# A change to a kernel

A Trainium2 kernel in Tile. Each change is traced through the code before it is run; then its result is given, and at the end why.

## The inputs

From the reference program:

~~~python
D_MODEL = 1024
BATCH = 1
SEQ = 512
DEPTH = 2
DEC_BATCH = 8
DEC_SEQ = 8
PAST_LEN = 2048
PAGE_SIZE = 128
RET_HEADS = 8
RET_DK = 64
RET_DV = 128
RET_CHUNK = 128
SWA_HEADS = 8
SWA_KV_HEADS = 2
SWA_GROUP = SWA_HEADS // SWA_KV_HEADS
SWA_HD = 64
WINDOW = 128
MEM_HEADS = 4
MEM_HD = 128
N_MEM = 256
D_FF = 4 * D_MODEL
ROPE_THETA = 10000.0
LN_EPS = 1e-5
GN_EPS = 1e-5
ALPHA = (2 * DEPTH) ** 0.25
BETA = (8 * DEPTH) ** -0.25
RET_QK_W = RET_HEADS * RET_DK
RET_V_W = RET_HEADS * RET_DV
SWA_Q_W = SWA_HEADS * SWA_HD
SWA_KV_W = SWA_KV_HEADS * SWA_HD
MEM_W = MEM_HEADS * MEM_HD
IN_WIDTHS = (RET_QK_W, RET_QK_W, RET_V_W, RET_V_W, SWA_Q_W, SWA_KV_W, SWA_KV_W, MEM_W, D_MODEL, D_MODEL, D_MODEL)
IN_IS_VALUE = (False, False, True, False, False, False, True, False, False, False, False)
IN_W = sum(IN_WIDTHS)
IN_OFFSETS = [int(o) for o in np.cumsum(IN_WIDTHS)[:-1]]
kernel_name = 'hybrid_retention_sinkswa_memxattn_step'
F32 = jnp.float32
~~~

The reference program's inputs, by name, type and shape:

~~~text
x_prompt: float32 [1, 512, 1024]
x_sample: float32 [8, 8, 1024]
state_ret: float32 [2, 8, 8, 64, 128]
cache_swa_k: float32 [2, 8, 128, 2, 64]
cache_swa_v: float32 [2, 8, 128, 2, 64]
cache_mem_k: float32 [2, 8, 256, 4, 128]
cache_mem_v: float32 [2, 8, 256, 4, 128]
mem_prompt: float32 [1, 256, 1024]
w_in: float32 [2, 1024, 7424]
w_br_ret: float32 [2, 1024, 1024]
w_br_swa: float32 [2, 512, 1024]
w_br_mem: float32 [2, 512, 1024]
w_out: float32 [2, 1024, 1024]
w_mem_kv: float32 [2, 1024, 1024]
attn_sinks: float32 [2, 8]
ret_gn_g: float32 [2, 8, 128]
ln1_g: float32 [2, 1024]
ln1_b: float32 [2, 1024]
w_up: float32 [2, 1024, 4096]
w_down: float32 [2, 4096, 1024]
ln2_g: float32 [2, 1024]
ln2_b: float32 [2, 1024]
~~~

## The kernel

This version passes the check below. Parts that the changes do not touch are left out, as marked.

~~~python
import numpy as np
import concourse.bass as bass
import concourse.bacc as bacc
import concourse.tile as tile
from concourse import mybir
from concourse.bass_utils import run_bass_kernel_spmd
F32 = mybir.dt.float32
F32R = mybir.dt.float32r
I32 = mybir.dt.int32
AF = mybir.ActivationFunctionType
ALU = mybir.AluOpType
AX = mybir.AxisListType
PSUM = bass.MemoryType.PSUM
DRAM = bass.MemoryType.DRAM
P = 128
D = 1024
SEQ = 512
DEPTH = 2
# ... lines 19 to 23 left out
NG = {"A": 288, "B": 288}
OFF = {"A": 0, "B": 288}
POFF = {"A": 32, "B": 0}
SOFF = {"A": 0, "B": 256}
# ... lines 28 to 34 stand in the diff
EARLY = 0.4
EARLY_PE = -0.8
LEAD = 13.0
FAR = 11.0
# ... lines 39 to 45 left out
N_T = 38
# ... lines 47 to 49 left out
COLS = dict(zip(
    ("rq", "rk", "rv", "rg", "sq", "sk", "sv", "mq", "gr", "gs", "gm"),
    (0, 512, 1024, 2048, 3072, 3584, 3712, 3840, 4352, 5376, 6400)))
def head_perm():
    n = np.arange(64)
    q, r = n // 32, n % 32
    return np.where(r < 16, q * 16 + r, 32 + q * 16 + (r - 16))
def gammas():
# ... lines 58 to 66 stand in the diff
    o += [("wo", m) for m in range(8)]
    o += [("up", m) for m in range(8)] + [("dh", 0, j) for j in ORDER_DH]
    for q in range(2, 8):
        for j in range(2):
# ... lines 71 to 75 left out
def pack_weights(w_in, w_br_ret, w_br_swa, w_br_mem, w_out, w_mem_kv, w_up, w_down):
# ... lines 77 to 86 left out
    for l in range(DEPTH):
        wb_swa = w_br_swa[l][swa_rows]
        for u, key in enumerate(order):
            k, m = key[0], key[1]
            if k in ("rq", "rk"):
                c = COLS[k] + np.concatenate([(2 * m) * 64 + perm, (2 * m + 1) * 64 + perm])
                v = full(w_in[l], c)
            elif k == "sq":
                c = COLS[k] + np.concatenate([m * 64 + perm, (4 + m) * 64 + perm])
                v = full(w_in[l], c)
            elif k == "sk":
# ... lines 98 to 138 left out
def make_consts():
# ... lines 140 to 157 left out
    rc = np.zeros((4, P, 512), np.float32)
# ... lines 159 to 193 left out
    off, parts, o = {}, [], 0
# ... lines 195 to 236 left out
class Clock:
# ... lines 238 to 240 left out
        self.mem = {}
# ... lines 242 to 245 left out
    def span(ap):
        step, rows = ap.ap[0]
        lo, p0 = ap.offset % step, ap.offset // step
        return lo, lo + sum((n - 1) * abs(st) for st, n in ap.ap[1:]) + 1, p0, p0 + rows
    def last(self, ap, kinds, eng=None):
        lo, hi, p0, p1 = self.span(ap)
# ... lines 252 to 256 left out
    def note(self, ap, kind, end, eng):
        lo, hi, p0, p1 = self.span(ap)
# ... lines 259 to 323 left out
class Pe(tuple):
    pass
class Filler:
# ... lines 327 to 332 left out
    def add(self, gen, lane=0):
        self.gens.append([gen, self.clock.now, lane])
        self.gens.sort(key=lambda r: r[2])
    def later(self, fn, wait, *aps):
        self.late.append((self.t + wait, fn, aps))
# ... lines 338 to 340 left out
        for _, f, _ in due:
# ... lines 342 to 369 left out
        return all(rec[0] is not gen for rec in self.gens)
    def push(self, gen):
        self.step(next(rec for rec in self.gens if rec[0] is gen))
    def finish(self, gen):
        for rec in list(self.gens):
            while rec[0] is gen and rec in self.gens:
                self.step(rec)
    def drain(self):
        self.flush()
        while self.gens:
            busy = set()
            for rec in list(self.gens):
                if rec[2] in busy:
                    continue
                busy.add(rec[2])
                self.step(rec)
class Builder:
    def __init__(self, nc, tc, I, O, coff, pools):
        self.tc, self.I, self.O, self.coff = tc, I, O, coff
        self.clock = Clock()
        self.nc = Engines(nc, self.clock)
        self.sb, self.ps, self.dr = pools
        self.n = 0
        self.fill = Filler(self.clock)
# ... lines 394 to 400 left out
        self.live = {}
        self.between = iter(())
        self.fill.tick = self.tick
    def tile(self, shape, dt=F32, tag="T", bufs=None):
        self.n += 1
        if bufs is None:
            tag, bufs = "T", N_T
        return self.sb.tile(shape, dt, tag=tag, name=f"{tag}{self.n}", bufs=bufs)
    def dram(self, shape, dt=F32):
        self.n += 1
        return self.dr.tile(shape, dt, tag=f"d{self.n}", name=f"d{self.n}", bufs=1)
# ... lines 412 to 420 left out
    def u(self, n=288):
        return self.tile([P, 288], tag="u", bufs=7)[:, :n]
    def tt(self):
        return self.tile([P, 288], tag="t", bufs=4)
    def small(self, n, tag):
# ... lines 426 to 430 left out
        ps = self.bank("a")
        for _ in range(WARM):
# ... lines 433 to 451 left out
        return getattr(self.nc, min(choices, key=lambda x: max(c.te[x[0]], t) + x[1])[0])
# ... lines 453 to 455 left out
    def rounded(self, hi, src):
        n = src.free_size()
        e = self.soonest((("scalar", 0.094 + n / 1200.0), ("vector", 0.2 + n / 1920.0)), src)
        (e.copy if e is self.nc.scalar else e.tensor_copy)(hi, src)
    def split_into(self, hi, lo, src, flexible=False):
# ... lines 461 to 464 left out
        self.nc.vector.tensor_tensor(lo, src, hi.bitcast(F32), ALU.subtract)
# ... lines 466 to 470 left out
    def split(self, i):
        u, k, b = self.items[i]
        if b is not None:
# ... lines 474 to 476 left out
        raw = self.raw.pop(u)
        hi = self.tile([P, 8, P], F32R)
        lo = self.tile([P, 8, P], F32R)
        if self.use[i] - self.fill.t > FAR and k[1] not in ("bs", "br") and u > 15 \
                and (k[1] != "dh" or k[2] == 0):
            self.nc.scalar.copy(hi, raw)
            self.nc.scalar.activation(lo, raw, AF.Copy, scale=-1.0)
            self.nc.gpsimd.dma_start(lo, raw, accum_op=ALU.add)
        else:
            self.split_into(hi, lo, raw, True)
        self.w[i] = (hi, lo)
        self.live[i] = 2
    def block(self, u, b):
        V = self.nc.vector
        key, far = self.items[self.split_next][1], self.use[self.split_next] - self.fill.t
        ra, rb = self.raw[u - 1], self.raw[u]
        if b == 1:
            sa, sb = self.tile([P, 8, P]), self.tile([P, 4, P], tag=("s", "rc")[u // 2 % 2], bufs=1)
            self.raw[u, "s"] = sa, sb
            V.tensor_tensor(sa.rearrange("p (e s) c -> p e s c", e=2), ra.rearrange("p (e s) c -> p e s c", e=2),
                            rb[:, 0:4].unsqueeze(1).to_broadcast([P, 2, 4, P]), ALU.add)
            V.tensor_tensor(sb, sa[:, 4:8], ra[:, 0:4], ALU.add)
        elif b > 1:
            sa, sb = self.raw[u, "s"]
        if b == 6:
            V.tensor_tensor(rb[:, 0:4], sb, rb[:, 4:8], ALU.add)
        src = (ra[:, 0:4], b and sb, b and sa[:, 0:4], b and sa[:, 4:8], rb[:, 4:8], ra[:, 4:8], rb[:, 0:4])[b] \
# ... lines 504 to 506 left out
        if b == 5 and key[1:3] == ("ua", 7) or b in (0, 4, 5) and key[1] == "xa" and far > FAR_BLOCK:
# ... lines 508 to 511 left out
        if b == 6:
            del self.raw[u - 1], self.raw[u], self.raw[u, "s"]
        return w[:, 0:4], w[:, 4:8]
    def tick(self):
# ... lines 516 to 518 left out
        if sum(self.live.values()) + (2 if self.items[i][2] is None else 1) > 2 * self.cap:
# ... lines 520 to 525 left out
    def feed(self):
        while self.dma_next <= min(self.items[self.split_next][0] + 2, DEPTH * UNITS - 1):
# ... lines 528 to 531 left out
    def run(self, steps, cap=3):
        self.cap = cap
        last = {}
        for i, (units, *_) in enumerate(steps):
            for u in units:
                last[u] = i
        for i, (units, fn, tick) in enumerate(steps):
            while units and self.split_next <= max(units):
                self.feed()
            fn()
            for u in units:
                if last[u] == i:
                    self.live.pop(u, None)
                    self.w.pop(u, None)
            if tick:
                self.fill.advance(tick)
    def gemm(self, ps, u, slots, xs, first=True, late="w"):
        hi, lo = self.w[u]
# ... lines 550 to 559 left out
    def mstep(self, u, g, X, evac, slots=range(8), tag="g", late="w"):
# ... lines 561 to 567 left out
    def both(self, u, X, evac, slots=range(8), tags="gg", late="w"):
        return [self.mstep(u, g, X, evac, slots, tag, late) for g, tag in zip("AB", tags)]
    def pair_steps(self, key, XT, evac, xbank="a"):
        V, S = self.nc.vector, self.nc.scalar
        st = {}
        def step(b, fn):
            it = self.item[key, b]
            def go():
                z = fn()
                self.gemm(z[0], it, range(4), lambda i: XT[b](i), z[1])
                z[2]()
            return ([it], go, 6 * mm_us(288))
        def bank(k, tag):
            st[k] = self.bank(tag)[:, :288]
            return st[k]
        def sub(k, a, b):
            st[k] = self.u()
            V.tensor_tensor(st[k], a, b, ALU.subtract)
        def e0():
            st["s1"] = self.u()
            S.copy(st["s1"], st["z"])
        def e1():
            sub("w", st.pop("v"), st.pop("s1"))
        def e2():
            sub("v7", st["w"], st["x"])
        def e3():
            sub("o", st.pop("v7"), st["y"])
            evac(1, "B", st.pop("o"))
        def e4():
            evac(0, "A", st.pop("z"))
        def e5():
            sub("o", st["w"], st.pop("x"))
            evac(1, "A", st.pop("o"))
        def e6():
            sub("o", st.pop("y"), st.pop("w"))
            evac(0, "B", st.pop("o"))
        return [step(0, lambda: (bank("z", "g"), True, e0)), step(1, lambda: (bank("v", "g"), True, e1)),
                step(2, lambda: (bank("x", xbank), True, e2)), step(3, lambda: (bank("y", "a"), True, e3)),
                step(4, lambda: (st["z"], False, e4)), step(5, lambda: (st["x"], False, e5)),
                step(6, lambda: (st["y"], False, e6))]
    def sums(self, parts, T):
        V, S = self.nc.vector, self.nc.scalar
        for h in range(2):
            b11, b21, b12, b22 = parts(h)
            yield (b11, b21, b12, b22)
            r = [self.tile([P, 4, 288]) for _ in range(2)]
            t = [[self.tile([P, 4, 288], F32R) for _ in range(2)] for _ in range(2)]
            V.tensor_tensor(r[0][:, 2:4], b22, b12, ALU.subtract)
            V.tensor_tensor(r[0][:, 0:2], b11, b12, ALU.subtract)
            V.tensor_tensor(r[1][:, 0:2], r[0][:, 2:4], b11, ALU.add)
            V.tensor_tensor(r[1][:, 2:4], r[1][:, 0:2], b21, ALU.subtract)
            T.append(t)
            for i in range(2):
                yield (r[i],)
                S.copy(t[i][0], r[i])
                yield (t[i][0],)
                V.tensor_tensor(t[i][1], r[i], t[i][0].bitcast(F32), ALU.subtract)
# ... lines 625 to 632 left out
        return {g: self.tile([P, 4, NG[g]], dt) for g in "AB"}
    def feat_tiles(self, nt):
        r = {}
        for g in "AB":
            r[g] = {"h": [], "l": []}
            for k in "hl":
                for j in range(nt):
                    r[g][k].append(self.tile([P, 4, NG[g]], F32R))
        return r
    def load_x(self, X):
# ... lines 643 to 653 left out
        def split():
            for i in range(4):
# ... lines 656 to 661 left out
                lo = self.tile([P, 4, NG[g]], F32R)
# ... lines 663 to 676 left out
    def start(self):
        M = self.M = {}
        mem = [self.tile([P, 4, 256]) for _ in range(2)]
# ... lines 680 to 684 left out
        parts = []
# ... lines 686 to 718 left out
        i = self.tile([P, n], I32, tag="gn", bufs=2)
        a = self.tile([P, n], F32, tag="gn", bufs=2)
        V.tensor_scalar(i, v.bitcast(I32), 1, None, ALU.logical_shift_right)
        V.tensor_scalar(out.bitcast(I32), i, -1.0, float(0x5F3759DF), ALU.mult, ALU.add)
        for _ in range(3):
# ... lines 724 to 726 left out
    def norm_ev(self, g, y, l, gi, eps, out, scale=None, bias=1.0):
        nc = self.nc
        V, S, T, G = nc.vector, nc.scalar, nc.tensor, nc.gpsimd
        n = NG[g]
        st = {}
        def gb(q):
            return self.par[:, l, gi + q:gi + q + 1], self.par[:, l, gi + 8 + q:gi + 9 + q]
        def mean(ps, src):
# ... lines 735 to 739 left out
            hi, lo = (self.tt()[:, :n].bitcast(F32R) for _ in range(2))
# ... lines 741 to 752 left out
        def half():
            c = st.pop("c")
            V.tensor_tensor(y[0], y[0], c.unsqueeze(1).to_broadcast([P, 4, n]), ALU.subtract)
            sq = self.tile([P, 4, n])
# ... lines 757 to 836 left out
        def ev(m, ps):
# ... lines 838 to 854 left out
            if m == 4:
                st["s2"] = self.tile([P, 512], tag={"A": "s", "B": "rc"}[g], bufs=1)[:, :n]
# ... lines 857 to 859 left out
            elif m > 4:
                sq = self.u(n)
                S.activation(sq, yt, AF.Square)
                if m == 7:
                    self.fill.finish(st["half"])
                if m == 7:
                    self.fill.flush()
                    self.pick(sq, st["s2"]).tensor_tensor(st["s2"], st["s2"], sq, ALU.add)
                    st["last"] = last()
                    self.fill.add(st["last"], 0)
                else:
                    self.fill.later(lambda: self.pick(sq, st["s2"], bias=bias).tensor_tensor(st["s2"], st["s2"], sq, ALU.add),
                                    2.0, sq)
        ev.st = st
# ... lines 874 to 877 left out
    def rope_evac(self, ps, out, o, n):
        V = self.nc.vector
        sh = self.u(n)
        V.stream_shuffle(sh, ps, SHUF)
# ... lines 882 to 888 stand in the diff
        g = gammas()
        h0 = 2 * p
        rc = self.tile([P, 512], tag="rc", bufs=1)
        nc.gpsimd.dma_start(rc, self.I["rc"][p])
        s0 = self.tile([P, 2, 512])
        nc.gpsimd.dma_start(s0, self.I["s0"][l, :, h0:h0 + 2, :])
        st = self.small(18, "rst")
        q, k = qk[:, 0], qk[:, 1]
        qp, kp = q[:, 32:544], k[:, 32:544]
        yield Pe((qk, rv, rvs))
# ... lines 899 to 901 left out
        self.split_into(v2[:64, 0], v2[:64, 1], rvs)
        S.copy(v2[64:], v2[:64])
        vz = [self.tile([P, 2, 4, P], F32R) for _ in range(2)]
# ... lines 905 to 911 left out
        for e in range(2):
            r = slice(e * 64, e * 64 + 64)
            for c in range(4):
                cs = slice(c * P, (c + 1) * P)
                T.matmul(pq[e][:, cs], lhsT=kp[r, cs], rhs=qp[r, cs], start=True, stop=True)
        yield (pq[0], rc)
        V.tensor_tensor(Pt[:, 0], pq[0].rearrange("p (c i) -> p c i", c=4),
                        rc[:, 0:P].unsqueeze(1).to_broadcast([P, 4, P]), ALU.mult)
        yield Pe((pq[1],))
# ... lines 921 to 924 left out
        for c in range(4):
            cs = slice(c * P, (c + 1) * P)
# ... lines 927 to 984 left out
        ps = [self.bank("a"), self.bank("a")]
# ... lines 986 to 993 left out
        nc.gpsimd.dma_start(self.O["state_s"][l, :, h0:h0 + 2, :], s0)
        yield Pe((s, Pt, kq[:, 1]))
        po = [self.bank("a"), self.bank("a")]
        for c in range(4):
            for e in range(2):
                o = po[e][:, c * P:(c + 1) * P]
                T.matmul(o, lhsT=Pt[:, e, c, :], rhs=rv[:, c, e * P:(e + 1) * P], start=True, stop=(c == 0))
                if c:
                    r = slice(e * 64, e * 64 + 64)
                    T.matmul(o, lhsT=kq[r, 1, c * P:(c + 1) * P], rhs=s[r, c - 1, :], start=False, stop=True)
        yield (po[0], po[1])
        bst = self.small(54, "bst")
        blocks = [po[e][:, c * P:(c + 1) * P] for c in range(4) for e in range(2)] + [so[:, 0:P]]
        for i, b in enumerate(blocks):
# ... lines 1008 to 1011 left out
        ve = self.small(9, "rve")
        V.tensor_scalar(ve, st.rearrange("p (i two) -> p i two", two=2)[:, :, 1], EPS, None, ALU.add)
        r = self.small(9, "rr")
        self.rsqrt(r, ve, 9)
        V.tensor_scalar(r, r, 0.5, None, ALU.mult)
        gn = self.tile([P, 2, 4, P])
        gs = self.u(P)
        nb = self.small(9, "rnb")
        V.scalar_tensor_tensor(nb, st.rearrange("p (i two) -> p i two", two=2)[:, :, 0], -1.0, r, ALU.mult, ALU.mult)
        yield (nb,)
        for i, b in enumerate(blocks):
            dst = gn[:, i % 2, i // 2, :] if i < 8 else gs
            if i % 2:
                V.tensor_scalar(dst, b, st[:, 2 * i:2 * i + 1], r[:, i:i + 1], ALU.subtract, ALU.mult)
# ... lines 1026 to 1032 stand in the diff
        T.transpose(pt[:, 0:P], gs, ident)
        ps = [self.bank("a"), self.bank("a")]
        for e in range(2):
            for c in range(4):
                T.transpose(ps[e][:, c * P:(c + 1) * P], gn[:, e, c, :], ident)
        m = h0 % 4
        for e in range(2):
            yield (ps[e],)
            V.scalar_tensor_tensor(wt[:, e, 32:544], ps[e], gg[:, e:e + 1], sg[:, e, 32:544], ALU.mult, ALU.mult)
# ... lines 1042 to 1056 stand in the diff
        m = self.small(8, "m1")
        es = self.small(8, "m2")
        den = self.small(8, "m3")
        for i, t in enumerate(sb):
            V.tensor_reduce(m[:, i * ng:(i + 1) * ng], t, AX.X, ALU.max)
            yield (m,)
        k = ng * len(sb)
# ... lines 1064 to 1068 left out
        for i, t in enumerate(sb):
# ... lines 1070 to 1077 left out
        for i, t in enumerate(sb):
            for j in range(ng):
                V.tensor_scalar(t[:, j], t[:, j], den[:, i * ng + j:i * ng + j + 1], None, ALU.mult)
            yield Pe((t,))
    def hi_lo(self, hi, lo, src):
        self.nc.scalar.copy(hi, src)
        yield (hi,)
        self.nc.vector.tensor_tensor(lo, src, hi.bitcast(F32), ALU.subtract)
    def swa_prompt(self, l, c, sq, sk, sv, SW):
        nc = self.nc
        V, S, T = nc.vector, nc.scalar, nc.tensor
# ... lines 1089 to 1095 left out
        sb = [self.tile([P, 4, w]) for _ in range(2)]
        if c:
            qs = self.tile([P, 2, 4, P], F32R)
            kt = self.tile([P, 2, 2, 256], F32R)
# ... lines 1100 to 1147 left out
        ps = self.bank("a")
# ... lines 1149 to 1153 left out
        st = self.tile([P, 2, 4, P], F32R)
        yield from self.hi_lo(st[:, 0], st[:, 1], ps.rearrange("p (i q) -> p i q", i=4))
        nc.gpsimd.dma_start(SW[:, :, :, OFF[g] + a:OFF[g] + a + P], st)
    def swa_sample(self, l, sq, sk, svs, SW):
        nc = self.nc
        V, S, T = nc.vector, nc.scalar, nc.tensor
# ... lines 1160 to 1164 left out
        sb = self.tile([P, 4, 160])
# ... lines 1166 to 1180 left out
        for kv in range(2):
            yield (pss[kv],)
            V.scalar_tensor_tensor(sb[:, 2 * kv:2 * kv + 2, :], pss[kv][:, :320].rearrange("p (f k) -> p f k", f=2),
                                   0.125, self.c("sm").unsqueeze(1).to_broadcast([P, 2, 160]), ALU.mult, ALU.add)
        del pss
        yield from self.softmax_swa([sb], 4, self.par[:, l, 48:52])
        pc = self.tile([P, 4, P])
        pn = self.tile([64, 2, P])
        ps = self.bank("a")
        p2 = self.bank("a")
        for j in range(4):
            T.transpose(ps[:, j * P:(j + 1) * P], sb[:, j, 0:P], ident)
            T.transpose(p2[:32, j * P:(j + 1) * P], sb[:, j, P:160], ident)
# ... lines 1194 to 1198 left out
        del ps, p2
        yield Pe((pc, pn, vc))
        for f in range(2):
            po = self.bank("a")
            fr = slice(f * 32, f * 32 + 32)
            for kv in range(2):
                d = slice(kv * 64, kv * 64 + 64)
                T.matmul(po[d, 0:P], lhsT=svs[fr, d], rhs=pn[fr, kv, :], start=True, stop=False,
# ... lines 1207 to 1210 left out
                             start=False, stop=(b4 == 3))
            yield (po,)
            o = po[:, 0:P].rearrange("p (b g t) -> p g b t", b=4, g=4)
            g = "AB"[f]
# ... lines 1215 to 1221 stand in the diff
        sc = 128.0 ** -0.5
        m = self.small(4, "mm")
        den = self.small(4, "md")
        q = self.tile([P, 2, 512], F32R)
        for i, g in enumerate("AB"):
            src, hi = mq[g][:, h, POFF[g]:POFF[g] + 256], q[:, 0, i * 256:(i + 1) * 256]
# ... lines 1228 to 1230 left out
        yield Pe((q, mk[1]))
        pss = [self.bank("a"), self.bank("a")]
        for c in range(4):
            for i, (a, b) in enumerate(((0, 0), (0, 1), (1, 0))):
                T.matmul(pss[c // 2][:, c % 2 * 256:(c % 2 + 1) * 256], lhsT=q[:, a, c * P:(c + 1) * P],
                         rhs=mk[b][:, h, :], start=(i == 0), stop=(i == 2))
        del q
        p = self.tile([P, 4, 256])
        for cp in range(2):
            yield (pss[cp],)
            V.tensor_reduce(m[:, 2 * cp:2 * cp + 2], pss[cp].rearrange("p (i k) -> p i k", i=2), AX.X, ALU.max)
# ... lines 1242 to 1248 left out
        del pss
        V.reciprocal(den, den)
        for c in range(4):
            V.tensor_scalar(p[:, c], p[:, c], den[:, c:c + 1], None, ALU.mult)
        yield Pe((p,))
        pss = [self.bank("a"), self.bank("a")]
        for kb in range(2):
# ... lines 1256 to 1263 stand in the diff
            self.rounded(pT[0][:, kb], pss[kb])
            yield (pT[0][:, kb],)
            V.tensor_tensor(pT[1][:, kb], pss[kb], pT[0][:, kb].bitcast(F32), ALU.subtract)
        del pss
        yield Pe((pT[1], mv[1]))
        ps = self.bank("a")
        for kb in range(2):
            for i, (a, b) in enumerate(((0, 0), (0, 1), (1, 0))):
# ... lines 1272 to 1286 stand in the diff
        V, S, T = nc.vector, nc.scalar, nc.tensor
        ident = self.c("ident")
        sc = 128.0 ** -0.5
        mm = self.c("mm").rearrange("p (b c) -> p b c", b=4)
        g = "AB"[f]
        cs = slice(SOFF[g], SOFF[g] + 32)
        qz = self.tile([P, 4, 4, 32])
        for b in range(4):
            V.tensor_tensor(qz[:, b], mq[g][:, :, cs],
                            mm[:, b].unsqueeze(1).to_broadcast([P, 4, 32]), ALU.mult)
        vt = []
        ps = self.bank("a")
        for b in range(4):
            yield Pe((kt[b], qz))
# ... lines 1301 to 1306 stand in the diff
        p = self.u(256)
        yield (ps,)
        V.tensor_reduce(m, ps[:, 0:256], AX.X, ALU.max)
        V.tensor_scalar(m, m, -sc, None, ALU.mult)
        yield (m,)
        S.activation(p, ps[:, 0:256], AF.Exp, bias=m, scale=sc, accum_out=den)
        yield Pe((p,))
        V.reciprocal(den, den)
        ps = self.bank("a")
# ... lines 1316 to 1325 left out
        for b in range(4):
            yield Pe((vt[b], pz))
# ... lines 1328 to 1332 left out
        o = self.u(P)
        yield (po,)
        V.tensor_scalar(o, po[:, 0:P], den, None, ALU.mult)
        yield Pe((o,))
# ... lines 1337 to 1344 stand in the diff
        ident = self.c("ident")
        uid = {k: self.item[(l,) + k, None] for k in unit_order() if k[0] not in ("ua", "ub", "xa", "xb")}
        M = self.M
        if l:
            self.fill.finish(self.memory)
        mk = self.tile([P, 4, 256])
        mv = self.tile([P, 2, 512])
        mkd = self.dram([P, 4, 256])
        mvd = self.dram([P, 2, 512])
        if l == 0:
            self.xs = self.dram([P, 8, TOK])
        steps = []
        def mk_ev(m, ps):
            S.copy(mk[:, m, :], ps)
        def mk_step(m):
            def fn():
                ps = self.bank("g")[:, :256]
                self.gemm(ps, uid["mk", m], list(range(8)),
                          lambda i: (M["h"][i // 4][:, i % 4, :], M["l"][i // 4][:, i % 4, :]))
                mk_ev(m, ps)
            return ([uid["mk", m]], fn, 6 * mm_us(256))
        if l == 0:
            steps.append(self.first(mk_ev))
        steps += [mk_step(m) for m in range(0 if l else START, 4)]
        mvps = {}
        def mv_step(i):
            def fn():
                if i == 0:
                    mvps[0], mvps[1] = self.bank("g"), self.bank("g")
                hi, lo = self.w[uid["mv", i]]
                hi = hi.rearrange("p (k a) c -> p k (a c)", k=2)
                lo = lo.rearrange("p (k a) c -> p k (a c)", k=2)
                for t in range(2):
                    for k in range(2):
# ... lines 1379 to 1384 left out
                        T.matmul(mvps[t], lhsT=xh, rhs=lo[:, k], start=False, stop=False)
                        T.matmul(mvps[t], lhsT=xl, rhs=hi[:, k], start=False, stop=(kk == 7))
                if i == 3:
                    for t in range(2):
                        S.copy(mv[:, t, :], mvps[t])
                    nc.gpsimd.dma_start(self.O["mv"][l], mv)
                    nc.gpsimd.dma_start(mvd, mv)
                    nc.gpsimd.dma_start(mkd, mk)
            return ([uid["mv", i]], fn, 3 * mm_us(512))
        steps += [mv_step(i) for i in range(4)]
        def mk_out():
            for kb in range(2):
                yield Pe((mk, self.cst))
                ps = self.bank("a")
                for h in range(4):
                    T.transpose(ps[:, h * P:(h + 1) * P], mk[:, h, kb * P:(kb + 1) * P], ident)
# ... lines 1401 to 1403 left out
                nc.gpsimd.dma_start(self.O["mk"][l, :, kb], t)
        steps.append(([], lambda: self.fill.add(mk_out(), 2), 0.0))
        self.run(steps, 2 * CAP_M if l else CAP_M)
        self.grd = {(g, k, h): self.dram([P, 4, 288], F32R) for g in "AB" for k in "hl" for h in range(2)}
# ... lines 1408 to 1414 stand in the diff
                for i, k in enumerate("hl"):
# ... lines 1416 to 1432 stand in the diff
            steps += self.both(uid["rk", p], X, rope_ev(1), late="w" if p else "x") + self.both(uid["rq", p], X, rope_ev(0))
            if p == 0 and l:
# ... lines 1435 to 1441 stand in the diff
                    for n, t in enumerate(ts):
                        g = "A" if t < 2 else "B"
                        a = POFF[g] + t % 2 * P
                        o = ps[:, n * 256:(n + 1) * 256]
                        for kk in range(8):
                            hi, lo = self.w[us[kk // 4]]
                            wh = hi.rearrange("p (k a) c -> p k (a c)", k=4)[:, kk % 4]
                            wl = lo.rearrange("p (k a) c -> p k (a c)", k=4)[:, kk % 4]
                            if t < 4:
                                xh = X[g]["h"][kk // 4][:, kk % 4, a:a + P]
                                xl = X[g]["l"][kk // 4][:, kk % 4, a:a + P]
                                T.matmul(o, lhsT=xh, rhs=wh, start=(kk == 0), stop=False)
                                T.matmul(o, lhsT=xh, rhs=wl, start=False, stop=False)
                                T.matmul(o, lhsT=xl, rhs=wh, start=False, stop=(kk == 7))
                            else:
                                T.matmul(o, lhsT=xs[:, kk], rhs=wh, start=(kk == 0), stop=False)
                                T.matmul(o, lhsT=xs[:, kk], rhs=wl, start=False, stop=(kk == 7))
                            if kk % 2:
                                self.fill.advance((6 if t < 4 else 4) * mm_us(256))
                    if ts[0] < 4:
                        S.copy(rv[:, ts[0]:ts[-1] + 1, :], ps.rearrange("p (t c) -> p t c", c=256))
                    else:
                        t = self.u(256)
                        S.copy(t[:64], ps[64:, :256])
                        V.tensor_tensor(rvs, ps[:64, :256], t[:64], ALU.add)
                return (us, fn, 0.0)
# ... lines 1468 to 1484 stand in the diff
        sv = skv[:, TOK:].rearrange("p (t c) -> p t c", t=4)
        svs = self.tile([64, P], tag="svs", bufs=1)
        sq = self.pair_tiles()
        def sv_ev(g, ps):
            n = NG[g]
            t = self.u(n)
            S.copy(t, ps)
            def gen():
                yield Pe((t,))
                pt = self.bank("a")
                for i in range(2):
                    T.transpose(pt[:, i * P:(i + 1) * P], t[:, POFF[g] + i * P:POFF[g] + (i + 1) * P], ident)
                T.transpose(pt[:32, 2 * P:3 * P], t[:, SOFF[g]:SOFF[g] + 32], ident)
                b = 0 if g == "A" else 2
                yield (pt,)
                V.tensor_copy(svs[16 * b:16 * b + 32], pt[:32, 2 * P:3 * P])
                V.tensor_copy(sv[:, b:b + 2, :], pt[:, 0:256].rearrange("p (t c) -> p t c", t=2))
# ... lines 1502 to 1508 stand in the diff
            if g == "B":
                def gen():
                    ss = self.u(64)
                    yield (sk,)
                    S.copy(ss.rearrange("p (f t) -> p f t", f=2), self.sample(sk))
                    yield Pe((ss,))
                    pt = self.bank("a")
                    T.transpose(pt[:, 0:P], sk[:, 416:544], ident)
                    T.transpose(pt[:64, P:2 * P], ss, ident)
                    t = self.u(256)
                    yield (pt[:, 0:P],)
                    V.tensor_copy(t[:, 0:P], pt[:, 0:P])
# ... lines 1521 to 1529 stand in the diff
                for j in range(2):
# ... lines 1531 to 1551 stand in the diff
                if not st:
                    st.append(self.tile([P, 4, 288]))
                S.activation(st[0][:, 2 * i + "AB".index(g)], ps, AF.Tanh, scale=0.5)
                if (i, g) == (0, "B"):
                    nc.scalar.dma_start(gd[j], st.pop())
            return ev
        mq = self.pair_tiles()
        def mq_pair(j):
            def ev(i, g, ps):
                S.copy(mq[g][:, 2 * j + i, :], ps)
            return ev
        mk, mv = [], []
        def mem_parts():
            for parts, d in ((mk, mkd), (mv, mvd)):
                t = self.tile(d.shape)
                nc.gpsimd.dma_start(t, d)
                parts += [self.tile(d.shape, F32R) for _ in range(2)]
                yield (t,)
# ... lines 1570 to 1603 stand in the diff
            def fn():
                t = self.tile([P, 4, 288])
                nc.sync.dma_start(t, gd[j])
                for i in range(2):
                    for k, g in enumerate("AB"):
                        ts[j // 4, 2 * (j % 4) + i, g] = t[:, 2 * i + k]
            return ([], fn, 0.0)
        def first_ev(m):
            def ev(g, ps):
                V.scalar_tensor_tensor(mg[m // 4][g][:, m % 4, :], ts.pop((0, m, g)), 1.0, ps, ALU.add, ALU.mult)
            return ev
        def add_ev(b, m, final=None):
            def ev(g, ps):
                w = self.u(NG[g])
                V.scalar_tensor_tensor(w, ts.pop((b, m, g)), 1.0, ps, ALU.add, ALU.mult)
                dst = mg[m // 4][g][:, m % 4, :]
                if final is None:
                    V.tensor_tensor(dst, dst, w, ALU.add)
                else:
# ... lines 1623 to 1625 left out
                    lo = final[g]["l"][m // 4][:, m % 4, :]
                    self.fill.later(lambda: V.tensor_tensor(lo, w, h.bitcast(F32), ALU.subtract), 1.5, h)
            return ev
        GR = {g: {"h": [], "l": []} for g in "AB"}
        def load_gr():
            for h in range(2):
                for g in "AB":
                    for k in "hl":
                        t = self.tile([P, 4, 288], F32R)
                        nc.gpsimd.dma_start(t, self.grd[g, k, h])
                        GR[g][k].append(t)
        steps = [gate(0)]
        for i in range(4):
            steps.append(gate(i + 1))
            for e in range(2):
                steps += self.both(uid["bs", i], SW, first_ev(2 * i + e), range(4 * e, 4 * e + 4))
            if i == 2:
                steps.append(([], load_gr, 0.0))
        self.run(steps, 2.5)
        del SW
        y = {}
        def load_y():
            for g in "AB":
                y[g] = [self.tile([P, 4, NG[g]]) for _ in range(2)]
                for j in range(2):
                    nc.scalar.dma_start(y[g][j], src[:, 4 * j:4 * j + 4, OFF[g]:OFF[g] + NG[g]])
        steps = []
# ... lines 1653 to 1660 stand in the diff
        steps = []
        for i in range(4):
            if i < 3:
                steps.append(gate(9 + i))
            if i == 3:
                steps.append(([], load_y, 0.0))
            for e in range(2):
                steps += self.both(uid["bm", i], ME, add_ev(2, 2 * i + e, M2), range(4 * e, 4 * e + 4))
        self.run(steps)
        del ME
        def skewed(keys, src, ev, skew, order="AB"):
            n = len(keys) - skew
            r = []
            for m in range(n):
                r += self.both(uid[keys[m]], src, ev(m))
            for g in order:
                r += [self.mstep(uid[keys[m]], g, src, ev(m)) for m in range(n, len(keys))]
            return r
        S.preload_act_table_set("natural_log_exp_and_others")
        X1 = {g: {"h": [], "l": []} for g in "AB"}
        n1 = {g: self.norm_ev(g, y[g], l, 0, 4 * EPS, X1, 2 * ALPHA) for g in "AB"}
        def wo_ev(m):
            def ev(g, ps):
                if (m, g) == (7, "B"):
                    self.fill.finish(n1["A"].st["last"])
                n1[g](m, ps)
            return ev
        self.run(skewed([("wo", m) for m in range(8)], M2, wo_ev, SKEW_WO), SKEW_WO + 1)
        del M2
        X2 = None if l == DEPTH - 1 else {g: {"h": [], "l": []} for g in "AB"}
        def up_ev(m, H):
            def ev(g, ps):
# ... lines 1693 to 1697 left out
                lo = H[g]["l"][0][:, m % 4, :]
# ... lines 1699 to 1701 left out
        H = [self.feat_tiles(1), self.feat_tiles(1)]
        steps = []
# ... lines 1704 to 1707 left out
        self.fill.drain()
        Ts = []
# ... lines 1710 to 1727 left out
        steps = []
# ... lines 1729 to 1733 left out
        XT = self.operands(X1, Ts)
# ... lines 1735 to 1752 left out
        H = {g: {k: [h[g][k][0] for h in H] for k in "hl"} for g in "AB"}
# ... lines 1754 to 1769 left out
def kernel(**inputs):
# ... lines 1771 to 1773 left out
    rope, rc, cst, coff = make_consts()
# ... lines 1775 to 1808 left out
    I = {k: nc.dram_tensor("in_" + k, v.shape, F32, kind="ExternalInput").ap() for k, v in ar.items()}
    O = {k: nc.dram_tensor("out_" + k, s, F32, kind="ExternalOutput").ap() for k, s in outs.items()}
    with tile.TileContext(nc) as tc:
        with tc.tile_pool(name="sb", bufs=1) as sb, tc.tile_pool(name="ps", bufs=1, space=PSUM) as ps, \
                tc.tile_pool(name="dr", bufs=1, space=bass.MemoryType.DRAM) as dr:
            with tc.manual_schedule():
                B = Builder(nc, tc, I, O, coff, (sb, ps, dr))
# ... lines 1816 to 1818 left out
                X = {}
# ... lines 1820 to 1823 left out
                for l in range(DEPTH):
                    X = B.layer(l, X)
                B.fill.drain()
# ... lines 1827 to 1834 left out
    mk = o["mk"].transpose(0, 2, 1, 3).reshape(DEPTH, 1, 256, 4, P)
    mv = o["mv"].transpose(0, 2, 1, 3).reshape(DEPTH, 1, 256, 4, P)
# ... lines 1837 to 1843 left out
~~~

## The check

Each version is built for the chip and then run in the instruction-level simulator with its race detector on. The run must end, and the outputs must be finite and agree with the reference within bounds. A version can fail by a data race, a semaphore race, a deadlock, NaN or inf, wrong values, a read of memory that it has not written, or a refusal by the build. The simulator fills memory that was never written with NaN and refuses most reads of bytes that still belong to an earlier tile. Tile gives a tile its slot at its first write; tiles of one tag take their slots in the order in which the code first writes them, while other ready work may be reordered; a deadlock over slots is found when the kernel is built.

## Change 1, to the kernel above

~~~diff
--- before.py
+++ after.py
@@ -28,7 +28,7 @@
 TOK = SEQ + NB * NT
 UNITS = 154
 ORDER_DH = (0, 2, 1, 3)
-PAIRS = [((k, 2 * i), (k, 2 * i + 1)) for k, n in (("gs", 4), ("gr", 4), ("gm", 4), ("mq", 2)) for i in range(n)]
+PAIRS = [((k, 2 * i), (k, 2 * i + 1)) for k, n in (("mq", 2), ("gs", 4), ("gr", 4), ("gm", 4)) for i in range(n)]
 SKEW_WO = 8
 SKEW_UP = 8
 LOOK = 24.0
@@ -58,9 +58,10 @@
     return 1.0 - np.exp2(-5.0 - np.arange(8, dtype=np.float64))
 def unit_order():
     o = [("mk", m) for m in range(4)] + [("mv", i) for i in range(4)]
-    for p in range(4):
-        o += [("rk", p), ("rq", p), ("rv", p, 0), ("rv", p, 1), ("rg", 2 * p), ("rg", 2 * p + 1)]
-    o += [("sv", 0), ("sk", 0)] + [("sq", m) for m in range(4)]
+    qkv = [[("rk", p), ("rq", p), ("rv", p, 0), ("rv", p, 1)] for p in range(4)]
+    rg = [[("rg", 2 * p), ("rg", 2 * p + 1)] for p in range(4)]
+    o += qkv[0] + [("sv", 0), ("sk", 0)] + rg[0] + [("sq", m) for m in range(4)]
+    o += qkv[1] + qkv[2] + rg[1] + qkv[3] + rg[2] + rg[3]
     for j in range(len(PAIRS)):
         o += [("xa", j), ("xb", j)]
     o += [("bs", i) for i in range(4)] + [("br", m) for m in range(8)] + [("bm", i) for i in range(4)]
@@ -882,7 +883,7 @@
         V.tensor_tensor(out, ps, self.rope[:, 0, o:o + n], ALU.mult)
         V.tensor_tensor(sh, sh, self.rope[:, 1, o:o + n], ALU.mult)
         V.tensor_tensor(out, out, sh, ALU.add)
-    def retention(self, l, p, qk, rv, rvs, sg, GR):
+    def retention(self, l, p, qk, rv, rvs, sgs, GR):
         nc = self.nc
         V, S, T = nc.vector, nc.scalar, nc.tensor
         ident = self.c("ident")
@@ -1026,7 +1027,10 @@
             else:
                 S.activation(dst, b, AF.Identity, scale=r[:, i:i + 1], bias=nb[:, i:i + 1])
         del po, so, blocks
-        yield Pe((gn, gs))
+        while p not in sgs:
+            yield 0.8
+        sg = sgs.pop(p)
+        yield Pe((gn, gs, sg))
         wt = self.tile([P, 2, TOK])
         gg = self.par[:, l, 32 + h0:34 + h0]
         pt = self.bank("a")
@@ -1042,15 +1046,18 @@
             V.scalar_tensor_tensor(self.sample(wt[:, e]), pt[:, e * 64:e * 64 + 64].rearrange("p (f t) -> p f t", f=2),
                                    gg[:, e:e + 1], self.sample(sg[:, e]), ALU.mult, ALU.mult)
         yield (wt,)
+        if p % 2 == 0:
+            for g_ in "AB":
+                GR[g_] = {k: self.tile([P, 4, NG[g_]], F32R) for k in "hl"}
         for g_ in "AB":
             src = wt[:, :, OFF[g_]:OFF[g_] + NG[g_]]
-            hi, lo = GR[g_]["h"][h0 // 4][:, m:m + 2, :], GR[g_]["l"][h0 // 4][:, m:m + 2, :]
+            hi, lo = GR[g_]["h"][:, m:m + 2, :], GR[g_]["l"][:, m:m + 2, :]
             S.copy(hi, src)
             yield (hi,)
             self.nc.vector.tensor_tensor(lo, src, hi.bitcast(F32), ALU.subtract)
             if p % 2:
                 for k in "hl":
-                    nc.gpsimd.dma_start(self.grd[g_, k, p // 2], GR[g_][k][p // 2])
+                    nc.gpsimd.dma_start(self.grd[g_, k, p // 2], GR[g_].pop(k))
     def softmax_swa(self, sb, ng, sink):
         nc = self.nc
         V, S = nc.vector, nc.scalar
@@ -1215,7 +1222,7 @@
             st = self.u(256).bitcast(F32R).rearrange("p (k g t) -> p k g t", k=2, g=4)
             yield from self.hi_lo(*(st[:, k].rearrange("p g (b t) -> p g b t", b=4) for k in range(2)), o)
             nc.gpsimd.dma_start(SW[:, :, :, f * 544:f * 544 + 32], st)
-    def mem_prompt(self, h, mq, mk, mv, ME, ahead=None):
+    def mem_prompt(self, h, mq, mk, mv, ME):
         nc = self.nc
         V, S, T = nc.vector, nc.scalar, nc.tensor
         ident = self.c("ident")
@@ -1256,8 +1263,6 @@
             for c in range(4):
                 T.transpose(pss[kb][:, c * P:(c + 1) * P], p[:, c, kb * P:(kb + 1) * P], ident)
         del p
-        if ahead is not None:
-            ahead()
         pT = [self.tile([P, 2, 512], F32R) for _ in range(2)]
         for kb in range(2):
             yield (pss[kb],)
@@ -1272,15 +1277,15 @@
                 T.matmul(ps, lhsT=mv[b][:, kb, h * P:(h + 1) * P], rhs=pT[a][:, kb, :], start=(kb == 0 and i == 0),
                          stop=(kb == 1 and i == 2))
         yield (ps,)
-        for i, g in enumerate("AB"):
-            cs = slice(POFF[g], POFF[g] + 256)
-            yield from self.hi_lo(ME[g]["h"][0][:, h, cs], ME[g]["l"][0][:, h, cs], ps[:, i * 256:(i + 1) * 256])
+        st = self.tile([P, 2, 512], F32R)
+        yield from self.hi_lo(st[:, 0], st[:, 1], ps)
+        nc.gpsimd.dma_start(ME[:, :, h, 32:544], st)
     def mem_load(self, name, l, b):
         t = self.tile([P, 4, 256] if name == "mck" else [P, 2, 512])
         self.nc.gpsimd.dma_start(t, self.I[name][l, b])
         return t
     def mem_ahead(self, kt, l, f):
-        kt += [self.mem_load("mck", l, f * 4 + b) for b in range(2)]
+        kt += [self.mem_load("mck", l, f * 4 + b) for b in range(4)]
         yield 0.0
     def mem_sample(self, kt, l, f, mq, ME):
         nc = self.nc
@@ -1301,6 +1306,7 @@
             for h in range(4):
                 T.matmul(ps[h * 32:h * 32 + 32, 0:256], lhsT=qz[:, b, h, :], rhs=kt[b][:, h, :],
                          start=(b == 0), stop=(b == 3), tile_position=(0, h * 32))
+            kt[b] = None
             vt.append(self.mem_load("mcv", l, f * 4 + b))
         m = self.small(1, "zm")
         den = self.small(1, "zd")
@@ -1337,8 +1343,9 @@
         ps = self.bank("a")
         T.transpose(ps[:, 0:P], o, ident)
         yield (ps[:, 0:P],)
-        yield from self.hi_lo(ME[g]["h"][0][:, :, cs], ME[g]["l"][0][:, :, cs],
-                              ps[:, 0:P].rearrange("p (h c) -> p h c", h=4))
+        st = self.u(256).bitcast(F32R).rearrange("p (k h c) -> p k h c", k=2, h=4)
+        yield from self.hi_lo(st[:, 0], st[:, 1], ps[:, 0:P].rearrange("p (h c) -> p h c", h=4))
+        nc.gpsimd.dma_start(ME[:, :, :, OFF[g] + SOFF[g]:OFF[g] + SOFF[g] + 32], st)
     def layer(self, l, X):
         nc = self.nc
         V, S, T = nc.vector, nc.scalar, nc.tensor
@@ -1408,7 +1415,8 @@
         swd = self.dram([P, 2, 4, TOK], F32R)
         gd = [self.dram([P, 4, 288]) for _ in range(12)]
         src = self.I["xT"] if l == 0 else self.xs
-        GR = {g: {"h": [], "l": []} for g in "AB"}
+        med = self.dram([P, 2, 4, TOK], F32R)
+        GR = {}
         xs = self.tile([P, 8, P], F32R)
         def stack():
             for j in range(2):
@@ -1416,17 +1424,13 @@
                     for f, g in enumerate("AB"):
                         S.copy(xs[:, 4 * j:4 * j + 4, 64 * i + 32 * f:64 * i + 32 * f + 32],
                                X[g][k][j][:, :, SOFF[g]:SOFF[g] + 32])
-        for p in range(4):
-            if p % 2 == 0:
-                for g in "AB":
-                    for k in "hl":
-                        GR[g][k].append(self.tile([P, 4, NG[g]], F32R))
+        sgs = {}
+        def qkv(p):
             qk = self.tile([P, 2, TOK])
             rv = self.tile([P, 4, 256])
             rvs = self.tile([64, 256], tag="rvs", bufs=2)
-            sg = self.tile([P, 2, TOK])
             steps = []
-            def rope_ev(idx, qk=qk):
+            def rope_ev(idx):
                 def ev(g, ps):
                     self.rope_evac(ps, qk[:, idx, OFF[g]:OFF[g] + NG[g]], OFF[g], NG[g])
                 return ev
@@ -1435,7 +1439,7 @@
                 steps = [steps[i] for i in (0, 2, 1, 3)]
             if p == 0:
                 steps = [self.lazy(s, self.before[g]) for s, g in zip(steps, "AABB" if l else "ABAB")]
-            def rv_step(ts, p=p, rv=rv, rvs=rvs):
+            def rv_step(ts):
                 us = [uid["rv", p, 0], uid["rv", p, 1]]
                 def fn():
                     ps = self.bank("g")
@@ -1468,17 +1472,25 @@
             if p == 0:
                 steps.append(([], stack, 0.0))
             steps += [rv_step([0, 1]), rv_step([2, 3]), rv_step([4])]
-            def rg_ev(e, sg=sg):
+            self.run(steps, 4)
+            gen = self.retention(l, p, qk, rv, rvs, sgs, GR)
+            self.fill.add(gen, 3)
+            return gen
+        def gates(p):
+            sg = self.tile([P, 2, TOK])
+            def rg_ev(e):
                 def ev(g, ps):
                     t = self.tt()[:, :NG[g]]
                     S.activation(t, ps, AF.Tanh, scale=0.5)
                     V.scalar_tensor_tensor(sg[:, e, OFF[g]:OFF[g] + NG[g]], t, 1.0, ps, ALU.add, ALU.mult)
                 return ev
+            steps = []
             for e in range(2):
                 steps += self.both(uid["rg", 2 * p + e], X, rg_ev(e))
             self.run(steps, 4)
-            self.fill.add(self.retention(l, p, qk, rv, rvs, sg, GR), 3)
-        del xs
+            sgs[p] = sg
+        ret = [qkv(0)]
+        small = []
         steps = []
         skv = self.tile([P, TOK + 4 * P])
         sk = skv[:, 0:TOK]
@@ -1502,7 +1514,8 @@
                 if g == "B":
                     nc.gpsimd.dma_start(self.O["swv_p"][l], sv[:, 3, :])
                     nc.gpsimd.dma_start(self.O["swv_s"][l], svs)
-            self.fill.add(gen(), 2)
+            small.append(gen())
+            self.fill.add(small[-1], 2)
         def sk_ev(g, ps):
             o = OFF[g]
             self.rope_evac(ps, sk[:, o:o + NG[g]], o, NG[g])
@@ -1521,9 +1534,26 @@
                     V.tensor_copy(t[:64, P:256], pt[:64, P:256])
                     nc.gpsimd.dma_start(self.O["swk_p"][l], t[:, 0:P])
                     nc.gpsimd.dma_start(self.O["swk_s"][l], t[:64, P:256])
-                self.fill.add(gen(), 2)
-        steps += self.both(uid["sv", 0], X, sv_ev) + self.both(uid["sk", 0], X, sk_ev)
-        Ts = []
+                small.append(gen())
+                self.fill.add(small[-1], 2)
+        self.run(self.both(uid["sv", 0], X, sv_ev) + self.both(uid["sk", 0], X, sk_ev), 4)
+        gates(0)
+        steps = []
+        for m in range(4):
+            def sq_ev(g, ps, m=m):
+                self.rope_evac(ps, sq[g][:, m, :], OFF[g], NG[g])
+            steps += self.both(uid["sq", m], X, sq_ev)
+        self.run(steps, 4)
+        for gen in small:
+            self.fill.finish(gen)
+        swa = [self.swa_prompt(l, c, sq, sk, sv, swd) for c in range(4)] + [self.swa_sample(l, sq, sk, svs, swd)]
+        for gen in swa:
+            self.fill.add(gen, 4)
+        del sq, sk, sv, svs, skv, steps, small
+        ret += [qkv(1), qkv(2)]
+        gates(1)
+        ret.append(qkv(3))
+        del xs
         def reload(h):
             t = [self.tile([P, 4, 288]) for _ in range(2)]
             for i, g in enumerate("AB"):
@@ -1531,21 +1561,21 @@
                     nc.gpsimd.dma_start(t[i][:, 2 * j:2 * j + 2],
                                         src[:, 4 * j + 2 * h:4 * j + 2 * h + 2, OFF[g]:OFF[g] + NG[g]])
             return [t[i][:, 2 * j:2 * j + 2] for i in range(2) for j in range(2)]
-        tx = self.sums(reload, Ts)
-        for m in range(4):
-            def sq_ev(g, ps, m=m):
-                self.rope_evac(ps, sq[g][:, m, :], OFF[g], NG[g])
-            if m == 2:
-                steps.append(([], lambda: self.fill.add(tx, 1), 0.0))
-            steps += self.both(uid["sq", m], X, sq_ev)
-        del GR
-        self.run(steps)
-        self.fill.drain()
-        del tx
+        Ts, got = [], []
+        def halves(h):
+            if h == 0:
+                got.extend([reload(0), reload(1)])
+            return got.pop(0)
+        tx = self.sums(halves, Ts)
+        self.fill.add(tx, 3)
+        gates(2)
+        gates(3)
+        for gen in ret + [tx]:
+            self.fill.finish(gen)
+        del tx, ret
         XT = self.operands(X, Ts)
-        for c in range(4):
-            self.fill.add(self.swa_prompt(l, c, sq, sk, sv, swd), 3)
-        self.fill.add(self.swa_sample(l, sq, sk, svs, swd), 3)
+        for k in "hl":
+            X["B"][k][0] = None
         def gate_pair(j):
             st = []
             def ev(i, g, ps):
@@ -1570,34 +1600,34 @@
                 self.rounded(parts[0], t)
                 yield (parts[0],)
                 V.tensor_tensor(parts[1], t, parts[0].bitcast(F32), ALU.subtract)
-        SW = {g: {} for g in "AB"}
-        def load_sw():
-            self.fill.drain()
+        def back(d, parts):
             for g in "AB":
                 for i, k in enumerate("hl"):
-                    SW[g][k] = [self.tile([P, 4, 288], F32R)]
-                    nc.gpsimd.dma_start(SW[g][k][0], swd[:, i, :, OFF[g]:OFF[g] + NG[g]])
-        steps = []
-        for j in range(12):
-            steps += self.pair_steps((l, "xa", j), XT, gate_pair(j), "g")
-        steps.append(([], load_sw, 0.0))
-        for j in range(2):
-            steps += self.pair_steps((l, "xa", 12 + j), XT, mq_pair(j), "g")
-            if j == 0:
-                steps.append(([], lambda: self.fill.add(mem_parts(), 2), 0.0))
-        self.run(steps, 3.5)
-        self.fill.drain()
-        del X, XT, Ts, sq, sk, sv, svs, skv
-        ME = self.feat_tiles(1)
-        mem = []
+                    parts[g][k] = [self.tile([P, 4, 288], F32R)]
+                    nc.gpsimd.dma_start(parts[g][k][0], d[:, i, :, OFF[g]:OFF[g] + NG[g]])
+        SW, ME = ({g: {} for g in "AB"} for _ in range(2))
+        mem = [mem_parts()] + [self.mem_prompt(h, mq, mk, mv, med) for h in range(4)]
         for f in range(2):
             kt = []
-            def more(kt=kt, f=f):
-                kt += [self.mem_load("mck", l, f * 4 + b) for b in (2, 3)]
-            mem += [self.mem_prompt(2 * f, mq, mk, mv, ME), self.mem_ahead(kt, l, f),
-                    self.mem_prompt(2 * f + 1, mq, mk, mv, ME, more), self.mem_sample(kt, l, f, mq, ME)]
-        for gen in mem:
-            self.fill.add(gen, 3)
+            mem += [self.mem_ahead(kt, l, f), self.mem_sample(kt, l, f, mq, med)]
+        def load_sw():
+            for gen in swa:
+                self.fill.finish(gen)
+            back(swd, SW)
+        def load_me():
+            for gen in mem:
+                self.fill.finish(gen)
+            back(med, ME)
+        steps = []
+        for j in range(2):
+            steps += self.pair_steps((l, "xa", j), XT, mq_pair(j), "g")
+        steps.append(([], lambda: [self.fill.add(gen, 4) for gen in mem], 0.0))
+        for j in range(12):
+            if j == 11:
+                steps.append(([], load_sw, 0.0))
+            steps += self.pair_steps((l, "xa", 2 + j), XT, gate_pair(j), "g")
+        self.run(steps, 3.5)
+        del X, XT, Ts, mq, steps
         mg = [self.pair_tiles(), self.pair_tiles()]
         ts = {}
         def gate(j):
@@ -1653,8 +1683,9 @@
         for m in range(8):
             if m % 2 == 0:
                 steps.append(gate(5 + m // 2))
+            if m == 6:
+                steps.append(([], load_me, 0.0))
             steps += self.both(uid["br", m], GR, add_ev(1, m))
-        steps.append(([], lambda: [self.fill.finish(gen) for gen in mem], 0.0))
         self.run(steps, 2.5)
         del GR
         M2 = self.feat_tiles(2)
~~~

### Trace

1. The diff, hunk by hunk.
 - `PAIRS`: the mq pairs move to the front, so (xa, 0..1) are mq and 2..13 are gs, gr, gm.
 - `unit_order`: qkv0, sv, sk, rg0, sq0..3, qkv1, qkv2, rg1, qkv3, rg2, rg3, then the pairs.
 - `retention`: takes a dict `sgs`, waits for its gate, allocates the `GR` tiles (tag T) itself and pops them after the store.
 - `mem_prompt`, `mem_sample`, `mem_ahead`: results go to a DRAM tile through staging tiles; four key tiles are loaded at once, and `kt[b] = None` drops them one by one.
 - `layer`: `qkv(p)` and `gates(p)` are split; swa moves to lane 4 and runs beside retention; `tx` moves to lane 3; two drains go; `X["B"][k][0] = None`; mq pairs run first and mem joins lane 4; `load_me` runs at br m == 6.
 - Tags touched: T (38 slots), u (7), `rc` and `s` (1 slot each, through the timing of blocks), and banks "a".

2. Does the weight order match the consumption order? Units per layer up to the pairs: 8 (mk, mv) + 16 (qkv) + 8 (rg) + 2 + 4 = 38, the same as before. The calls run qkv(0), sv, sk, gates(0), sq, qkv(1), qkv(2), gates(1), qkv(3), gates(2), gates(3). This is the order in `unit_order`. It closes.

3. Do the pairs still meet their gates? mq uses `(l, "xa", j)` for j = 0, 1, and the gates use `2 + j` with `gd[j]`, j = 0..11. Pairs 2..5 are gs, 6..9 gr, 10..13 gm, and `ts[j // 4, ...]` reads the same numbering. It closes.

4. Is `med` fully written before `back(med, ME)`? Prompts write `ME[:, :, h, 32:544]` for h = 0..3. Samples write `OFF[g] + SOFF[g]`: A gives 0:32, B gives 288 + 256 = 544:576. Together they cover 0..575 for both k. `load_me` finishes every mem generator before it issues the loads, and Tile tracks the DRAM tile. Shapes agree: `st` is [P, 2, 512], and the sample's is [P, 2, 4, 32], exactly 256 columns of `u`. It closes.

5. Does `X["B"][k][0] = None` remove an operand? `reload` returns b11, b21, b12, b22, so the B half 0 is b12. `sums` makes b22-b12, b11-b12 and two further sums from these; the three plain operands of the seven products are then b11, b21, b22. Block b12 is in no plain product. `operands` is left out, so this is only as far as the printed sums go. No failure follows.

6. Can a name be dead when read? `del xs` follows qkv(3), the last `rv_step`. `small` generators are finished before `del sk`. The swa generators hold their own arguments. `mk, mv = [], []` rebinds a cell that `mk_out` reads; the drain before it is gone, but `mk_out` has had all of the qkv phases in lane 2. It is likely finished.

7. `GR`: p = 0 creates four tiles, p = 1 stores them and pops; p = 2, 3 likewise. Retentions are serial in lane 3, so p = 1 never precedes p = 0. Can `while p not in sgs: yield 0.8` spin for ever? `finish` is called on `ret` only after gates(3), so every key exists. It closes.

8. The one-slot tags. `retention` begins with `rc = self.tile([P, 512], tag="rc", bufs=1)` and a DMA into it, then V multiplies by it (`rc[:, 0:P]`). `block` at b == 1 takes `tag=("s", "rc")[u // 2 % 2], bufs=1`, and keeps it in `self.raw[u, "s"]` until b == 6, whose `V.tensor_tensor(rb[:, 0:4], sb, ...)` still reads it. Which tag does the first pair use? In layer 0, xa 0 is unit 38 and xb 0 is unit 39; `block` reads `raw[u - 1]` and `raw[u]`, so u = 39, 39 // 2 = 19, odd: tag `rc`.

9. Can block 1 of pair 0 be issued before retention(3) has opened its `rc`? Retention(3) sits behind retention(2) in lane 3, and retention(2) cannot leave `while p not in sgs` until `sgs[2] = sg`, which comes after the whole run of gates(2). So retention(3) opens `rc` during gates(3) or later, in the `finish` loop.
   Split-ahead in gates(2) runs under cap 4, so the limit is 8. While rg 4 is in use, rg 4..7 can fill 8. After rg 4 is popped, 6 remain; block 0 makes 7 and block 1 makes 8, and neither is `> 2 * self.cap`. One unit is 48 matmuls at N = 288, about 5.8 us by the Trainium skill's warm gap (TensorE: N/2.4 + 2.5 ns). During rg 5, block 1 is therefore some 13 to 19 us ahead, below `LOOK = 24.0` if that constant bounds the distance. The rest of `tick` is left out.

10. What follows if block 1 goes first? The order on Vector is: `sb` written into `rc`'s only slot; later retention(3)'s multiply by its own `rc`; later still, in the pair run, block 6, the last read of `sb`. Retention(3)'s load waits for the slot, Vector waits for the load at the multiply, and block 6 stands behind that multiply. The loop closes: slot held by `sb`, released by block 6, block 6 behind the multiply, multiply behind the load. The whole kernel is traced inside `with tc.manual_schedule():`, which keeps each engine's instructions in the order written, so Vector does not step over the multiply.
   Can block 6 come earlier? With blocks 0 to 5 live beside rg 7 the limit is 8 (2 + 6), so block 6 would make 9 while rg 7 is held. Even with it free, the pairs' run starts only after `for gen in ret + [tx]: self.fill.finish(gen)`. Within gates(3) block 6 is not reached.

11. Why did the older order avoid this? There retention(3) was added after the last rg, with no gate to wait for, and sv, sk and sq0..3 (six units, about 35 us) followed under cap 3. Its `rc` opened at once and was read long before pair 0 came within reach. The new code replaces that distance by two rg units.

12. Other pressure, briefly. Lanes 3 and 4 now hold "a" banks together: `po` and `so` are three for retention, and swa adds up to two more. The bank count is left out. T holds X, eight weight tiles, xs, sq, skv, swa temporaries and a parked retention, near 38; the total cannot be formed. Both would fail in the same form, a wait for a slot.

13. Weighing. Data layout, order of units, DRAM round trips and names all close. The one fault with a printed mechanism is the single `rc` slot: pair 0's `sb` can take it before retention(3) does, and nothing printed stops that. It is met at build time, as a cycle over slots. The remaining doubt is a guard in the unseen part of `tick`. The forecast is a deadlock.

Verdict before the run: it deadlocks (chance of passing: 32 in 100).

### Result

The version deadlocked.

~~~text
DeadlockException: Deadlock detected!
Tile rc488_3263 (needed by I-3264, InstDMACopy from kernel.py::314) is waiting for a slot of tag 'rc' of pool 'sb' (bufs=1); all of that tag's slots are held by rc468_3127.
If the tiles on a line above must be live at the same time, raise bufs= for their tag or give some of them another tag.
  line 1842, in kernel: with tile.TileContext(nc) as tc:
~~~

## Trying a fix

Steps 8 to 10 already have this fault. The waiting tile rc488_3263 fits retention(3)'s `rc`, needed by its load I-3264; the holder rc468_3127 is likely pair 0's `sb` from block 1. With `bufs=1` the two close the cycle of step 10.

~~~diff
--- before.py
+++ after.py
@@ -401,4 +401,5 @@
         self.use = plan(self.items)
         self.live = {}
+        self.ret_open = False
         self.between = iter(())
         self.fill.tick = self.tick
@@ -518,5 +519,6 @@
         if i >= n or self.use[i] > self.fill.t + LOOK:
             return
-        if sum(self.live.values()) + (2 if self.items[i][2] is None else 1) > 2 * self.cap:
+        if self.ret_open and self.items[i][2] == 1 or \
+                sum(self.live.values()) + (2 if self.items[i][2] is None else 1) > 2 * self.cap:
             return
         c = self.clock
@@ -1426,4 +1428,5 @@
                                X[g][k][j][:, :, SOFF[g]:SOFF[g] + 32])
         sgs = {}
+        self.ret_open = True
         def qkv(p):
             qk = self.tile([P, 2, TOK])
@@ -1573,4 +1576,5 @@
         for gen in ret + [tx]:
             self.fill.finish(gen)
+        self.ret_open = False
         del tx, ret
         XT = self.operands(X, Ts)
~~~

Block 1 is the only printed block that opens `s` or `rc`, and no run inside the held span demands it, so every retention opens and reads its one-slot tiles first, in both layers. No tile is added, and `sa` opens later. The patch relies on the left-out body of the `tick` condition being a refusal. The T total, the `a` banks in lanes 3 and 4 and the later mem schedule were not reached in full and may hide a second slot fault. Chance of passing: 66 in 100.

The patched version passed the check.

The pass bears out that an early block 1 formed the cycle; the patched version was not run on a chip. The try calls the body of the `tick` condition left out, but the context lines of its own diff print it as `return`, so that it refuses needed no guess. The message does not say which retention waits: that it is retention(3) rests on step 9, and the patch holds block 1 back for all four. The patch cures the fault for the check. It gives up splitting blocks 1 to 6 ahead until `ret` and `tx` finish, in layer 1 too, where pair 0 takes `s`. Clearing `ret_open` as soon as retention(3) has read its one-slot tiles could be narrower.

## Why change 1 failed

A tile that takes the only slot of its tag must be releasable without work that itself waits for that slot. The single slot comes from `bufs=1` in the code, and the order of first writes within a tag from the check's text. Before the change, retention(3) had no gate to wait for, and six further units, sv, sk and sq0..3, lay between it and pair 0.

On a chip. The build stops while the instructions are being ordered, so no program exists and nothing reaches a chip.

The trace in hindsight. The forecast was right, and for the right cause. The result settles step 9's doubt, whether unseen `tick` lines guard the case: the wait did form, and the patched version, which holds back block 1, passes.

Step 1 is false in "two drains go": three `self.fill.drain()` calls are removed (after the sq run, in `load_sw`, and after the pairs' run).

Step 11's "Its `rc` opened at once" is a guess, as lane 3 may queue it behind earlier retentions. Step 10's "Within gates(3) block 6 is not reached" also rests on left-out `tick` lines: `run` pops rg 7 before its last `advance`. Step 12's T and bank doubts, and step 6's "likely finished", remain in the patched version, which met the check.

To carry over. When a change reorders weight units or lets a generator park, list every user of each `bufs=1` tag and check that prefetched work cannot take the slot before the parked one, with its release issued only afterwards.
